# A change to a kernel

A Trainium2 kernel in Tile. Each change is traced through the code before it is run; then its result is given, and at the end why.

## The inputs

From the reference program:

~~~python
D_MODEL = 1024
BATCH = 1
SEQ = 512
DEPTH = 1
CHUNK = 64
Q_BLOCK = 128
HEAD_DIM = 64
N_HEADS_SB = 8
N_HEADS_FOX = 8
D_SB = N_HEADS_SB * HEAD_DIM
D_FOX = N_HEADS_FOX * HEAD_DIM
N_BRANCH = 2
IN_SIZES = (D_SB, D_SB, D_SB, D_SB,
            D_FOX, D_FOX, D_FOX, D_FOX,
            N_HEADS_FOX,
            N_BRANCH * D_MODEL)
D_IN = sum(IN_SIZES)
EPS = 1e-6
NEG_BIG = -1e30
N_MEM = 256
MIX_WIDTH = D_MODEL
DA_WIDTH = MIX_WIDTH // 2
CV_WIDTH = MIX_WIDTH - DA_WIDTH
DA_HEADS = 4
DA_VDIM = DA_WIDTH // DA_HEADS
DA_QKDIM = DA_VDIM // 2
ROT_DIM = DA_QKDIM // 4
ROPE_THETA = 500000.0
CV_KERNEL = 31
X_HEADS = 4
X_HEAD_DIM = D_MODEL // X_HEADS
D_FF = 2816
FFN_KERNEL = 3
Q_COLS = DA_HEADS * 2 * DA_QKDIM
K_COLS = DA_HEADS * 2 * DA_QKDIM
V_COLS = DA_HEADS * DA_VDIM
CV_COLS = 2 * CV_WIDTH
IN_COLS = Q_COLS + K_COLS + V_COLS + CV_COLS
_drawn_inputs = setup_inputs
def setup_inputs(seed=0):
    out = dict(first_inputs(seed))
    for name, value in second_inputs(seed + 1).items():
        if name != "x":
            out[name + "_2"] = value
    return out
def setup_inputs(seed=0):
    import zlib
    import numpy as np
    out = dict(_drawn_inputs(seed))
    spreads = {}
    factors = {'norm_g': 5.564,
     'b_gate': 8.0,
     'norm_mix_g_2': 3.1,
     'lam_q1_2': 8.0,
     'lam_k1_2': 2.839,
     'subln_g_2': 5.929,
     'cv_dw_b_2': 3.525,
     'cv_ln_g_2': 6.006,
     'cv_ln_b_2': 6.723,
     'norm_cross_g_2': 8.0,
     'norm_mem_g_2': 8.0,
     'norm_ffn_g_2': 3.988,
     'norm_final_g_2': 2.855}
    for name, (base, spread) in spreads.items():
        noise = np.random.default_rng([zlib.crc32(name.encode()), seed]).standard_normal(out[name].shape)
        drawn = base * np.exp(spread * noise) if base else spread * noise
        out[name] = __import__('jax').numpy.asarray(drawn.astype(out[name].dtype))
    for name, factor in factors.items():
        out[name] = (out[name] * factor).astype(out[name].dtype)
    return out
~~~

## The kernel

This version passes the check below. Parts that the changes do not touch are left out, as marked.

~~~python
from contextlib import ExitStack
import concourse.bass as bass
import concourse.tile as tile
from concourse import mybir
from concourse._compat import with_exitstack
F32 = mybir.dt.float32
F32R = mybir.dt.float32r
BF16 = mybir.dt.bfloat16
I32 = mybir.dt.int32
AF = mybir.ActivationFunctionType
ALU = mybir.AluOpType
AX = mybir.AxisListType
PSUM = bass.MemoryType.PSUM
DRAM = bass.MemoryType.DRAM
P = 128
T = 512
NT = 4
D = 1024
KD = 8
NM = 256
NF = 22
EPS = 1e-6
NEG = -1e30
LAM_INIT = 0.2
PI = 3.1415925
C2PI = (6.28125, 0.0019350051879882812, 3.019813448190689e-07)
UNITS = {}
N_UNITS = 0
def _add(name, n):
    global N_UNITS
    UNITS[name] = N_UNITS
    N_UNITS += n
for _name, _n in (
    ("shift", 8), ("scale", 8), ("mgate", 8), ("va", 4), ("za", 4), ("zb", 4), ("qa", 4), ("ka", 4),
    ("wf", 1), ("vb", 4), ("qb", 4), ("kb", 4), ("g", 16), ("osb", 4), ("ofox", 4), ("wout", 8),
    ("u2", 8), ("v2", 4), ("q2", 4), ("k2", 4), ("mk", 8), ("mv", 8), ("wo2c", 4), ("wo2a", 4), ("cq", 8), ("co", 8),
# ... lines 37 to 39 left out
VEC = {}
N_VEC = 0
def _vadd(name, n):
    global N_VEC
    VEC[name] = (N_VEC, n)
    N_VEC += n
# ... lines 46 to 52 left out
CST = {"ident": (0, 128), "freq": (128, 8), "msb": (136, 128), "mfox": (264, 128), "sel": (392, 1024)}
N_CST = 1416
START_LO = "D"
AR_BUFS = 4
B1_LO = "DP"
B2_LO = "DP"
DENSE_LO = "DP"
FFN_LO = "DP"
CONV_POOL = 7
QK_BUFS = 7
N_ZB = 3
TR_TAG = "pv"
HT_TAG = "z"
CP_BUFS = 6
END_POOL = ((1, 2, 3, 4, 5, 6), (2, 5))
END_PAIRS = (0, 2, 4, 6)
CQ_PS = "zlzlllll"
GLU_LO = "PPD"
MIX = "u0 u1 u2 u3 q0 f0 q1 f1 v1 v0 f3 b0 b1 c b3 f2 l b2"
@with_exitstack
def block_kernel(ctx, tc, wts, vec, c_row, lam_v, cst, x_t, mem_t, mem_n, pos, out):
    nc = tc.nc
    pe, act, dve, pool = nc.tensor, nc.scalar, nc.vector, nc.gpsimd
    def f32(ap):
        return ap.bitcast(F32)
    const = ctx.enter_context(tc.tile_pool(name="const", bufs=1))
    wrp = ctx.enter_context(tc.tile_pool(name="wr", bufs=3))
    whp = ctx.enter_context(tc.tile_pool(name="wh", bufs=3))
    wlp = ctx.enter_context(tc.tile_pool(name="wl", bufs=3))
    hp = ctx.enter_context(tc.tile_pool(name="h", bufs=24))
    smp = ctx.enter_context(tc.tile_pool(name="small", bufs=2))
    dramp = ctx.enter_context(tc.tile_pool(name="dram", bufs=1, space=DRAM))
    ps = ctx.enter_context(tc.tile_pool(name="ps", bufs=1, space=PSUM))
    def ps_lin(n=T):
        return ps.tile([P, n], F32, tag="lin", bufs=3, name="lin")
    def ps_z():
        return ps.tile([P, T], F32, tag="z", bufs=3, name="z")
    def ps_pv():
        return ps.tile([P, T], F32, tag="pv", bufs=1, name="pv")
    def ps_sm():
        return ps.tile([P, T], F32, tag="sm", bufs=1, name="sm")
    def htile(dt=F32R):
        return hp.tile([P, T], dt, tag="h", name="h")
    def mm(o, lhsT, rhs, start, stop):
        pe.matmul(o, lhsT=lhsT, rhs=rhs, start=start, stop=stop, skip_group_check=True)
    def load(i, n=D):
        raw = wrp.tile([P, D], F32, tag="wr", name="wr")
        nc.sync.dma_start(out=raw[:, :n], in_=wts[i, :, :n])
        return raw
    lo_on = {"D": dve, "P": pool}
    lo_seq = ["D", 0]
    def lo_engine():
        lo_seq[1] += 1
        return lo_on[lo_seq[0][lo_seq[1] % len(lo_seq[0])]]
    def split(raw, n=D):
        hi = whp.tile([P, D], F32R, tag="wh", name="wh")
        lo = wlp.tile([P, D], F32R, tag="wl", name="wl")
        act.copy(out=hi[:, :n], in_=raw[:, :n])
        lo_engine().tensor_tensor(out=lo[:, :n], in0=raw[:, :n], in1=f32(hi[:, :n]), op=ALU.subtract)
        return hi, lo
    def unit(name, j, n=D):
        return split(load(UNITS[name] + j, n), n)
    def mm3(o, wh, wl, xh, xl, start, stop):
        mm(o, wh, xh, start, False)
        mm(o, wh, xl, False, False)
        mm(o, wl, xh, False, stop)
    def lin_k(o, w, off, xs, start=True, stop=True):
        wh, wl = w
        n = len(xs)
        for j, (xh, xl) in enumerate(xs):
            c = slice(off + j * P, off + (j + 1) * P)
            mm3(o, wh[:, c], wl[:, c], xh, xl, start and j == 0, stop and j == n - 1)
    def chunk(name, c, xs, ps_=None):
        o = (ps_ or ps_lin)()
        lin_k(o, unit(name, c), 0, xs)
        return o
    def tok(name, xs, parts=(0,), ps_=None):
        banks = {p: [o(), o()] for p, o in zip(parts, ps_ or [ps_lin] * len(parts))}
        for kk in range(2):
# ... lines 132 to 143 left out
        return [banks[p] for p in parts]
    def split_sb(src, hi=None, lo=None):
        hi = htile() if hi is None else hi
        lo = htile() if lo is None else lo
        act.copy(out=hi, in_=src)
        dve.tensor_tensor(out=lo, in0=src, in1=f32(hi), op=ALU.subtract)
        return hi, lo
    def scaled_split(src, g):
        hi, lo = htile(), htile()
        act.activation(out=hi, in_=src, func=AF.Identity, scale=g)
        dve.scalar_tensor_tensor(out=lo, in0=src, scalar=g, in1=f32(hi), op0=ALU.mult, op1=ALU.subtract)
        return hi, lo
    vecs = const.tile([P, N_VEC], F32, name="vecs")
    idf = const.tile([P, P + 8], F32, name="idf")
    start = ExitStack()
    st = start.enter_context(tc.tile_pool(name="start", bufs=1))
    xt0 = st.tile([P, KD, T], F32, name="xt0")
    nc.sync.dma_start(out=vecs, in_=vec)
    nc.sync.dma_start(out=idf, in_=cst[:, :P + 8])
    def V(name, j=0, n=1):
        o = VEC[name][0] + j
        return vecs[:, o:o + n]
    def C(name):
        o, n = CST[name]
        return csts[:, o:o + n]
    ones = const.tile([P, P], F32, name="ones")
    dve.memset(ones, 1.0)
    warm = const.tile([P, 1], F32, name="warm")
# ... lines 172 to 174 left out
    identb = const.tile([P, P], BF16, name="identb")
    identr = const.tile([P, P], F32R, name="identr")
    act.copy(out=identr, in_=ident)
    msb = const.tile([P, P], BF16, name="msb")
    mfox = const.tile([P, P], BF16, name="mfox")
    def col_sums(accs):
        o = ps_sm()
        for a, acc in enumerate(accs):
            for i in range(NT):
                pe.matmul(o[:, a * NT + i:a * NT + i + 1], lhsT=acc[:, i * P:(i + 1) * P],
                          rhs=ones[:, 0:1], start=True, stop=True)
        return o[:, :len(accs) * NT]
    def rsq_v(o, v, eng=dve):
        w = o.shape[1]
        t = smp.tile([P, 16], F32, tag="rq", name="rq")[:, :w]
        act.activation(out=t, in_=v, func=AF.Sqrt)
        dve.reciprocal(out=o, in_=t)
        eng.tensor_tensor(out=t, in0=o, in1=o, op=ALU.mult)
        eng.tensor_tensor(out=t, in0=t, in1=v, op=ALU.mult)
        eng.tensor_scalar(out=t, in0=t, scalar1=-0.5, scalar2=1.5, op0=ALU.mult, op1=ALU.add)
        eng.tensor_tensor(out=o, in0=o, in1=t, op=ALU.mult)
    def rsq_bits(o, v):
        w = o.shape[1]
        y, t, g = (smp.tile([P, 16], F32, tag="rq" + n, name="rq")[:, :w] for n in "ytg")
        dve.tensor_scalar(out=y.bitcast(I32), in0=v.bitcast(I32), scalar1=1, scalar2=None,
                          op0=ALU.arith_shift_right)
        dve.tensor_scalar(out=y.bitcast(I32), in0=y.bitcast(I32), scalar1=-1, scalar2=0x5F3759DF,
                          op0=ALU.mult, op1=ALU.add)
        dve.tensor_scalar(out=g, in0=v, scalar1=-0.5, scalar2=None, op0=ALU.mult)
        for n in range(3):
            dve.tensor_tensor(out=t, in0=y, in1=y, op=ALU.mult)
            dve.tensor_tensor(out=t, in0=t, in1=g, op=ALU.mult)
            dve.scalar_tensor_tensor(out=o if n == 2 else y, in0=t, scalar=1.5, in1=y, op0=ALU.add, op1=ALU.mult)
    def rsq(o, src, n, eng=dve):
        v = smp.tile([P, 16], F32, tag="rv", name="rv")[:, :o.shape[1]]
        dve.tensor_scalar(out=v, in0=src, scalar1=1.0 / n, scalar2=EPS, op0=ALU.mult, op1=ALU.add)
        rsq_v(o, v, eng)
    def bcast_mm(col, b, nt=NT, eng=dve):
        ch = smp.tile([P, NT], F32R, tag="bch", name="bch")
        cl = smp.tile([P, NT], F32R, tag="bcl", name="bcl")
        act.copy(out=ch[:, :nt], in_=col)
        eng.tensor_tensor(out=cl[:, :nt], in0=col, in1=f32(ch[:, :nt]), op=ALU.subtract)
        for i in range(nt):
            o = b[:, i * P:(i + 1) * P]
            mm(o, ch[:, i:i + 1].to_broadcast([P, P]), identr, i == 0, False)
            mm(o, cl[:, i:i + 1].to_broadcast([P, P]), identr, False, i == nt - 1)
    def bcast(col, o, nt=NT, eng=dve):
        b = ps_sm()
        bcast_mm(col, b, nt, eng)
        act.copy(out=o, in_=b[:, :nt * P])
    def add_squares(acc, src, first, scale=1.0):
        if first:
            act.activation(out=acc, in_=src, func=AF.Square, scale=scale)
        else:
            q = smp.tile([P, T], F32, tag="sq", name="sq")
            act.activation(out=q, in_=src, func=AF.Square, scale=scale)
            pool.tensor_tensor(out=acc, in0=acc, in1=q, op=ALU.add)
    kv_d = dramp.tile([4, P, D], F32, name="kv_d")
    ma_d = dramp.tile([KD, P, T], F32, name="ma_d")
    shift = const.tile([P, KD], F32, name="shift")
    gain = const.tile([P, KD], F32, name="gain")
    mgate = const.tile([P, KD], F32, name="mgate")
    crow = st.tile([1, D], F32, name="crow")
    nc.sync.dma_start(out=crow, in_=c_row)
    cb = st.tile([P, D], F32, name="cb")
    ms = []
    mrc = st.tile([P, 2], F32, name="mrc")
    mrb = st.tile([P, NM], F32, name="mrb")
    def memory():
        mem_r = mem_t.rearrange("(k p) m -> p k m", p=P)
        msum = st.tile([P, 2], F32, name="msum")
        for j in range(2):
            raw = st.tile([P, D], F32, tag="mr", bufs=4, name="mr")
            nc.sync.dma_start(out=raw.rearrange("p (k m) -> p k m", k=4), in_=mem_r[:, 4 * j:4 * j + 4])
            for a in range(2):
                hi, lo = htile(), htile()
                src = raw[:, a * T:(a + 1) * T]
                for e in range(2):
                    k = 4 * j + 2 * a + e
                    m = slice(e * NM, (e + 1) * NM)
                    g = V("g_mem", k)
                    act.activation(out=hi[:, m], in_=src[:, m], func=AF.Identity, scale=g)
                    dve.scalar_tensor_tensor(out=lo[:, m], in0=src[:, m], scalar=g, in1=f32(hi[:, m]),
                                             op0=ALU.mult, op1=ALU.subtract)
                    ms.append((hi[:, m], lo[:, m]))
        for i in range(2):
            raw = st.tile([P, D], F32, tag="mr", bufs=4, name="mr")
            nc.sync.dma_start(out=raw, in_=mem_n[i * P:(i + 1) * P])
            act.activation(out=raw, in_=raw, func=AF.Square, accum_out=msum[:, i:i + 1])
        rsq(mrc, msum, D)
        bcast(mrc, mrb, 2)
    def mem_k(c):
        o = ps_lin()
        lin_k(o[:, :NM], unit("mk", c), 0, ms)
        q = st.tile([P, NM], F32, tag="kvo", bufs=2, name="kvo")
        dve.tensor_tensor(out=q, in0=o[:, :NM], in1=mrb, op=ALU.mult)
        nc.gpsimd.dma_start(out=kv_d[c // 4, :, (c % 4) * NM:(c % 4 + 1) * NM], in_=q)
    def mem_v(h):
        o = ps_lin()
        for kk in range(2):
            wh, wl = unit("mv", 2 * h + kk)
            for j in range(4):
                k = 4 * kk + j
                xh, xl = ms[k]
                c = slice(j * 256, (j + 1) * 256)
                for i in range(2):
                    oo = o[:, i * 256:(i + 1) * 256]
                    t = slice(i * P, (i + 1) * P)
                    mm(oo, xh[:, t], wh[:, c], k == 0 and i == 0, False)
                    mm(oo, xh[:, t], wl[:, c], False, False)
                    mm(oo, xl[:, t], wh[:, c], False, k == 7)
        for i in range(2):
            q = st.tile([P, NM], F32, tag="kvo", bufs=2, name="kvo")
            act.activation(out=q, in_=o[:, i * 256:(i + 1) * 256], func=AF.Copy, scale=mrc[:, i:i + 1])
            nc.gpsimd.dma_start(out=kv_d[2 + i, :, h * 256:(h + 1) * 256], in_=q)
    lo_seq[:] = START_LO, -1
    memory()
    for a in range(2):
        o = ps_lin()
        mm(o, ones[0:1], crow[:, a * T:(a + 1) * T], True, True)
        act.copy(out=cb[:, a * T:(a + 1) * T], in_=o)
    gain0 = st.tile([P, KD], F32, name="gain0")
    dve.scalar_tensor_tensor(out=gain0, in0=V("b_scale", 0, KD), scalar=1.0, in1=V("norm_g", 0, KD),
                             op0=ALU.add, op1=ALU.mult)
    mod = st.tile([P, 2 * KD], F32, name="mod")
    def ada(j):
        for n, name in enumerate(("shift", "scale")):
            r = st.tile([P, D], F32, tag="ar", bufs=AR_BUFS, name="ar")
            nc.sync.dma_start(out=r, in_=wts[UNITS[name] + j])
            dve.scalar_tensor_tensor(out=r, in0=r, scalar=1.0, in1=cb, op0=ALU.mult, op1=ALU.mult,
                                     accum_out=mod[:, 2 * j + n:2 * j + n + 1])
        act.activation(out=shift[:, j:j + 1], in_=mod[:, 2 * j:2 * j + 1], func=AF.Identity, bias=V("b_shift", j))
        act.activation(out=gain[:, j:j + 1], in_=mod[:, 2 * j + 1:2 * j + 2], func=AF.Identity, scale=V("norm_g", j),
                       bias=gain0[:, j:j + 1])
    def row_norm():
        cs = ps_sm()
        for k in range(KD):
            q = st.tile([P, T], F32, tag="xq", bufs=4, name="xq")
            act.activation(out=q, in_=xt0[:, k], func=AF.Square)
            for i in range(NT):
                mm(cs[:, i:i + 1], q[:, i * P:(i + 1) * P], ones[:, 0:1], k == 0 and i == 0, k == KD - 1)
        xrc = st.tile([P, NT], F32, name="xrc")
        rsq(xrc, cs[:, :NT], D)
        xrb = st.tile([P, T], F32, name="xrb")
        bcast(xrc, xrb)
        return xrb
    hs = []
    for j in range(KD):
        mem_k(j)
        if j == 0:
            for k in range(0, KD, 2):
                nc.sync.dma_start(out=xt0[:, k:k + 2], in_=x_t[k * P:(k + 2) * P].rearrange("(k p) t -> p k t", p=P))
        ada(j)
        if j == 1:
            xrb = row_norm()
        if j % 2:
            mem_v(j // 2)
    for j in range(KD):
        xk = xt0[:, j]
        dve.tensor_tensor(out=xk, in0=xk, in1=xrb, op=ALU.mult)
        act.activation(out=xk, in_=xk, func=AF.Identity, scale=gain[:, j:j + 1], bias=shift[:, j:j + 1])
        hs.append(split_sb(xk))
    csts = st.tile([P, D], F32, tag="ar", bufs=AR_BUFS, name="csts")
    nc.sync.dma_start(out=csts[:, :CST["sel"][0]], in_=cst[:, :CST["sel"][0]])
    dve.tensor_copy(out=identb, in_=ident)
    dve.tensor_copy(out=msb, in_=C("msb"))
    dve.tensor_copy(out=mfox, in_=C("mfox"))
    start.close()
    ROWS = (((0, 0),), ((1, 0), (3, 384)), ((2, 0),))
    BW = (512, 512, 256)
    COLS = (((3, 0),), ((2, 0), (0, 384)), ((1, 0),))
    E, O = slice(0, 64), slice(64, 128)
    class Lows:
        def __init__(self, ap, n=2):
            self.t, self.n = [], 0
            for j in range(n):
                le, lo = (ap.tile([P, T], F32R, name=f"kl{j}{x}") for x in "eo")
                pool.memset(f32(le[O]), 0.0)
                pool.memset(f32(lo[E]), 0.0)
                self.t.append((le, lo))
        def next(self):
            self.n += 1
            return self.t[self.n % len(self.t)]
    def qk_tiles(ap, lows, n=8):
        return [ap.tile([P, T], F32R, tag="qk", bufs=n, name="qk") for _ in range(4)] + [lows.next()]
    def q_stack(o, scale, qe, qo):
        act.activation(out=qe[E], in_=o[E], func=AF.Copy, scale=scale)
        act.activation(out=qo[O], in_=o[O], func=AF.Copy, scale=scale)
        dve.scalar_tensor_tensor(out=qe[O], in0=o[E], scalar=scale, in1=f32(qe[E]), op0=ALU.mult, op1=ALU.subtract)
        dve.scalar_tensor_tensor(out=qo[E], in0=o[O], scalar=scale, in1=f32(qo[O]), op0=ALU.mult, op1=ALU.subtract)
    def k_stack(o, ke, ko, kl):
        act.copy(out=ke[E], in_=o[E])
        act.copy(out=ko[O], in_=o[O])
        nc.sync.dma_start(out=f32(ke[O]), in_=f32(ke[E]))
        nc.sync.dma_start(out=f32(ko[E]), in_=f32(ko[O]))
        dve.tensor_tensor(out=kl[0][E], in0=o[E], in1=f32(ke[E]), op=ALU.subtract)
        dve.tensor_tensor(out=kl[1][O], in0=o[O], in1=f32(ko[O]), op=ALU.subtract)
    def row_scores(zz, i, odd, qkt, mask, first, extra=None):
        qe, qo, ke, ko, kl = qkt
        q, k = (qo, ko) if odd else (qe, ke)
        t = slice(i * P, (i + 1) * P)
        mm(zz, q[:, t], k[:, i * P:], first, False)
        mm(zz, q[:, t], kl[odd][:, i * P:], False, False)
        if extra is not None:
            sel, f = extra
            mm(zz, sel, f[:, i * P:], False, False)
        mm(zz[:, :P], identb, mask, False, True)
    def transposed(pt, ap, ps_=ps_z):
        out_ = {}
        where = {i: (b, o) for b, parts in enumerate(ROWS) for i, o in parts}
        for b, parts in enumerate(COLS):
# ... lines 386 to 391 left out
            hi = ap.tile([P, BW[b]], F32R, tag=f"th{b}", bufs=1, name="th")
            lo = ap.tile([P, BW[b]], F32R, tag=f"tl{b}", bufs=1, name="tl")
# ... lines 394 to 398 left out
    def p_tiles(ap):
        return [ap.tile([P, BW[b]], F32, tag=f"p{b}", bufs=2, name="p") for b in range(3)]
    b1 = ExitStack()
    b1p = b1.enter_context(tc.tile_pool(name="b1", bufs=1))
    gp = b1.enter_context(tc.tile_pool(name="gp", bufs=1))
    selr = gp.tile([P, 8, P], F32R, name="selr")
    sels = wrp.tile([P, D], F32, tag="wr", name="wr")
# ... lines 406 to 408 left out
    ap = at_st.enter_context(tc.tile_pool(name="att", bufs=1))
    lows = Lows(ap)
    mixed = [ps_lin, ps_z]
    def ps_mixed():
        return mixed.pop()()
    def values(name, first=False):
        v = ap.tile([P, NT, 4, 4, 64], F32R, tag="v", name="v")
# ... lines 416 to 428 left out
    def silu(name, c):
        o = chunk(name, c, hs)
        t = ap.tile([P, T], F32, tag="zs", bufs=4, name="zs")
        act.activation(out=t, in_=o, func=AF.Sigmoid)
        dve.tensor_tensor(out=t, in0=o, in1=t, op=ALU.mult)
        return t
    def qk(qn, kn, c):
        qe, qo, ke, ko, kl = qkt = qk_tiles(ap, lows)
        q_stack(chunk(qn, c, hs), 0.125, qe, qo)
        k_stack(chunk(kn, c, hs), ke, ko, kl)
        return qkt
    def head_out(v, p, odd, tt, zs):
        pv = ps_pv()
        for c in (3, 2, 1, 0):
            w = (c + 1) * P
            vs = v[:, c, p, 2 * odd:2 * odd + 2].rearrange("p a d -> p (a d)")
            mm(pv[:, :w], vs, tt[c][0], c == 3, False)
            mm(pv[:, :w], vs, tt[c][1], False, c == 0)
        r, x = (O, E) if odd else (E, O)
        y = ap.tile([P, T], F32, tag="y", bufs=2, name="y")
        act.copy(out=y[r], in_=pv[x])
        dve.tensor_tensor(out=y[r], in0=pv[r], in1=y[r], op=ALU.add)
        pool.tensor_tensor(out=zs[r], in0=zs[r], in1=y[r], op=ALU.mult)
    def stick_head(qkt, v, p, odd, zs):
        pt = p_tiles(ap)
        for b, parts in enumerate(ROWS):
# ... lines 455 to 458 left out
            om = ap.tile([P, T], F32, tag="om", bufs=2, name="om")
# ... lines 460 to 481 left out
    lamt = smp.tile([P, T], F32, tag="sq", name="lamt")
# ... lines 483 to 486 left out
    lams = smp.tile([P, 2], F32, tag="nm2", bufs=4, name="lams")
    dve.tensor_reduce(out=lams, in_=lw, axis=AX.X, op=ALU.add)
    act.activation(out=lams, in_=lams, func=AF.Exp)
    nlam = const.tile([P, 1], F32, name="nlam")
# ... lines 491 to 495 left out
    ft = gp.tile([P, T], F32, tag="f", bufs=3, name="ft")
    fm = gp.tile([P, T], F32, tag="f", bufs=3, name="fm")
    nF = gp.tile([P, T], F32R, name="nF")
# ... lines 499 to 506 left out
    fh = gp.tile([P, T], F32R, tag="f", bufs=3, name="fh")
    act.copy(out=fh, in_=fm)
# ... lines 509 to 511 left out
    def gate_chunk(c):
        o = chunk("g", c, hs)
        t = gp.tile([P, T], F32, tag="gt", bufs=8, name="gt")
        act.activation(out=t, in_=o, func=AF.Sigmoid, bias=V("b_gate", c))
        return t
    g0 = []
    def gate_ada(q):
        acc = gp.tile([P, 256], F32, tag="acc", bufs=2, name="acc")
# ... lines 520 to 532 left out
    def first_branch(j):
        w = unit("osb", j)
        for b in range(2):
            o = ps_lin()
            lin_k(o, w, b * 512, ya)
            c = 2 * j + b
            dve.tensor_tensor(out=g0[c], in0=o, in1=g0[c], op=ALU.mult)
            nc.sync.dma_start(out=ma_d[c], in_=g0[c])
    def fox_head(qkt, v, p, odd, zs):
        pt = p_tiles(ap)
        for b, parts in enumerate(ROWS):
# ... lines 544 to 547 left out
            for i, o in parts:
                zz = z[:, o:o + T - i * P]
                pp = pt[b][:, o:o + T - i * P]
                nm = smp.tile([P, 1], F32, tag="nm", bufs=4, name="nm")
                dve.reduce_max(out=nm, in_=zz, axis=AX.X, negate=True)
                sm = smp.tile([P, 1], F32, tag="smc", bufs=4, name="smc")
# ... lines 554 to 576 left out
    xr_st = ctx.enter_context(tc.tile_pool(name="xres", bufs=1, side="right"))
    xr = xr_st.tile([P, KD, T], F32, name="xr")
# ... lines 579 to 582 left out
    for j in range(4):
        w = unit("ofox", j)
        for b in range(2):
# ... lines 586 to 588 left out
            ma = gp.tile([P, T], F32, tag="f", bufs=3, name="ma")
# ... lines 590 to 593 left out
    gfm = const.tile([P, KD], F32, name="gfm")
    dve.tensor_tensor(out=gfm, in0=V("final_g", 0, KD), in1=V("g_mix", 0, KD), op=ALU.mult)
    nacc = xr_st.tile([P, 2, T], F32, name="nacc")
# ... lines 597 to 605 left out
    r1c = const.tile([P, NT], F32, name="r1c")
    r12c = const.tile([P, NT], F32, name="r12c")
    rb = xr_st.tile([P, 2, T], F32, name="rb")
    cs = col_sums([nacc[:, 0], nacc[:, 1]])
    t4 = const.tile([P, NT], F32, name="t4")
    t5 = const.tile([P, NT], F32, name="t5")
# ... lines 612 to 621 left out
    b2 = ExitStack()
    b2p = b2.enter_context(tc.tile_pool(name="b2", bufs=1))
    lo_seq[:] = B2_LO, -1
    PADW = T + 30
    cps = {}
    def glu(c):
        cp = b2p.tile([P, PADW], F32, tag="cp", bufs=CP_BUFS, name="cp")
        pool.memset(cp[:, T:], 0.0)
        oa = chunk("u2", c, us)
        ob = chunk("u2", 4 + c, us)
        sg = b2p.tile([P, T], F32, tag="cpr", bufs=2, name="sg")
        dve.tensor_tensor(out=cp[:, :T], in0=oa, in1=rb[:, 0], op=ALU.mult)
        dve.tensor_tensor(out=sg, in0=ob, in1=rb[:, 0], op=ALU.mult)
        act.activation(out=sg, in_=sg, func=AF.Sigmoid)
        pool.tensor_tensor(out=cp[:, :T], in0=cp[:, :T], in1=sg, op=ALU.mult)
        cps[c] = cp
    posi = b2p.tile([P, NT], I32, name="posi")
    nc.sync.dma_start(out=posi, in_=pos)
    posf = b2p.tile([P, NT], F32, name="posf")
    dve.tensor_copy(out=posf, in_=posi)
    ang = b2p.tile([P, NT, 8], F32, name="ang")
    rk = b2p.tile([P, NT, 8], F32, name="rk")
    rkh = b2p.tile([P, NT, 8], F32, name="rkh")
    cosb = b2p.tile([P, NT, 8], F32, name="cosb")
    sinb = b2p.tile([P, NT, 8], F32, name="sinb")
    for i in range(NT):
        dve.tensor_scalar(out=ang[:, i], in0=freq, scalar1=posf[:, i:i + 1], scalar2=None, op0=ALU.mult)
    MAGIC = 12582912.0
    def ts(o, i, a, op):
        dve.tensor_scalar(out=o, in0=i, scalar1=a, scalar2=None, op0=op)
# ... lines 652 to 665 left out
    sg8 = b2p.tile([P, 1], F32, name="sg8")
    dve.tensor_scalar(out=sg8, in0=V("subln"), scalar1=1.0 - LAM_INIT, scalar2=None, op0=ALU.mult)
    def rotated(name, half):
        res = []
        for tp, o in enumerate(tok(name, us, (half,))[0]):
# ... lines 671 to 678 left out
            ra, rb_, rc, rd = (smp.tile([P, 2, 4, 8], F32, tag="ro" + x, bufs=1, name="ro") for x in "abcd")
# ... lines 680 to 687 left out
    def head_t(qs, a):
        z = {"z": ps_z, "lin": ps_lin, "pv": ps_pv}[HT_TAG]()
        for i in range(NT):
            pe.transpose(z[:, i * P:(i + 1) * P], qs[i // 2][:, i % 2, a * P:(a + 1) * P], ident)
        return z
    v2h = b2p.tile([P, NT, T], F32R, name="v2h")
    v2l = b2p.tile([P, NT, T], F32R, name="v2l")
    def values2(half):
        for tp, o in enumerate(tok("v2", us, (half,))[0]):
            for a in range(2):
                i = 2 * tp + a
                oo = o[:, a * 256:(a + 1) * 256]
                s = (slice(None), i, slice(half * 256, half * 256 + 256))
                act.activation(out=v2h[s], in_=oo, func=AF.Copy, scale=r12c[:, i:i + 1])
                dve.scalar_tensor_tensor(out=v2l[s], in0=oo, scalar=r12c[:, i:i + 1], in1=f32(v2h[s]),
                                         op0=ALU.mult, op1=ALU.subtract)
    lows2 = Lows(b2p, 1)
    def diff_front(h, qs, ks):
        qe, qo, ke, ko, kl = qkt = qk_tiles(b2p, lows2, QK_BUFS)
        q_stack(head_t(qs, h % 2), 0.125, qe, qo)
        k_stack(head_t(ks, h % 2), ke, ko, kl)
        pt, pq = ([b2p.tile([P, BW[b]], F32, tag=f"p{b}", bufs=4, name="p") for b in range(3)] for _ in range(2))
        s0 = smp.tile([P, NT], F32, tag="s0", name="s0")
        for b, parts in enumerate(ROWS):
# ... lines 712 to 715 left out
            for i, o in parts:
                n = slice(o, o + T - i * P)
                nm = smp.tile([P, 2], F32, tag="nm2", bufs=4, name="nm2")
                s_ = smp.tile([P, 1], F32, tag="smc", bufs=4, name="smc")
# ... lines 720 to 728 left out
    def diff_back(h, pt, s0):
        tt = transposed(pt, b2p, {"z": ps_z, "lin": ps_lin, "pv": ps_pv}[TR_TAG])
        pv = ps_pv()
        for c in (3, 2, 1, 0):
            hc = slice(h * P, (h + 1) * P)
            mm3(pv[:, :(c + 1) * P], v2h[:, c, hc], v2l[:, c, hc], tt[c][0], tt[c][1], c == 3, c == 0)
        ah = b2p.tile([P, T], F32, tag="at", bufs=2, name="ah")
        aq = smp.tile([P, T], F32, tag="sq", name="aq")
        act.copy(out=ah, in_=pv)
        act.activation(out=aq, in_=pv, func=AF.Square)
        dve.scalar_tensor_tensor(out=s0, in0=s0, scalar=EPS, in1=s0, op0=ALU.mult, op1=ALU.mult)
        dve.scalar_tensor_tensor(out=s0, in0=col_sums([aq]), scalar=1.0 / P, in1=s0, op0=ALU.mult, op1=ALU.add)
        rsq_bits(s0, s0)
        ar = smp.tile([P, T], F32, tag="sq", name="ar")
        bcast(s0, ar)
        dve.tensor_tensor(out=ah, in0=ah, in1=ar, op=ALU.mult)
        return scaled_split(ah, sg8)
    cacc, csum = [], []
    def conv():
        for c in range(4):
            cp = cps[c]
            def tap(j):
                return cp[:, 30 - j:30 - j + T], V("cv_w", c * 31 + j)
            ca = b2p.tile([P, PADW], F32, tag="cp", bufs=CP_BUFS, name="ca")[:, :T]
            x_, w_ = tap(0)
            dve.tensor_scalar(out=ca, in0=x_, scalar1=w_, scalar2=V("cv_b", c), op0=ALU.mult, op1=ALU.add)
            cb_ = (rb[:, 1], nacc[:, 0])[c % 2]
            for j in range(1, 1 + CONV_POOL):
                x_, w_ = tap(j)
                if j == 1:
                    act.activation(out=cb_, in_=x_, func=AF.Copy, scale=w_)
                else:
                    pr = b2p.tile([P, T], F32, tag="cpr", bufs=2, name="cpr")
                    act.activation(out=pr, in_=x_, func=AF.Copy, scale=w_)
                    pool.tensor_tensor(out=cb_, in0=cb_, in1=pr, op=ALU.add)
            for j in range(1 + CONV_POOL, 31):
                x_, w_ = tap(j)
                dve.scalar_tensor_tensor(out=ca, in0=x_, scalar=w_, in1=ca, op0=ALU.mult, op1=ALU.add)
            dve.tensor_tensor(out=ca, in0=ca, in1=cb_, op=ALU.add)
            cacc.append(ca)
            if c == 1:
                csum.append(nacc[:, 1])
                pool.tensor_tensor(out=csum[0], in0=cacc[0], in1=ca, op=ALU.add)
            elif c == 2:
                pool.tensor_tensor(out=csum[0], in0=csum[0], in1=ca, op=ALU.add)
    y2c = []
    def layer_norm():
        lmean = ps_lin()
        pe.matmul(lmean, lhsT=ones, rhs=csum[0], start=True, stop=False)
        pe.matmul(lmean, lhsT=ones, rhs=cacc[3], start=False, stop=True)
        lvar = ps_lin()
        for c in range(4):
            dve.scalar_tensor_tensor(out=cacc[c], in0=lmean, scalar=-1.0 / T, in1=cacc[c], op0=ALU.mult, op1=ALU.add)
            q = b2p.tile([P, T], F32, tag="cpr", bufs=2, name="cpr")
            act.activation(out=q, in_=cacc[c], func=AF.Square)
            if c % 2 == 0:
                qa = q
                continue
            pool.tensor_tensor(out=qa, in0=qa, in1=q, op=ALU.add)
            for i in range(NT):
                mm(lvar[:, i:i + 1], qa[:, i * P:(i + 1) * P], ones[:, 0:1], c == 1 and i == 0, c == 3)
        muc = b2p.tile([P, NT], F32, name="muc")
        rsq(muc, lvar[:, :NT], T)
        lr = ps_lin()
        bcast_mm(muc, lr)
        for c in range(4):
            dve.tensor_tensor(out=cacc[c], in0=cacc[c], in1=lr, op=ALU.mult)
            act.activation(out=cacc[c], in_=cacc[c], func=AF.Silu, scale=V("ln_g", c), bias=V("ln_b", c))
            y2c.append(split_sb(cacc[c]))
    qk_of, fronts, heads = {}, {}, {}
    for step in MIX.split():
# ... lines 800 to 813 left out
        elif step[0] == "c":
            conv()
        elif step[0] == "l":
            layer_norm()
    y2a = [heads[h] for h in range(4)]
# ... lines 819 to 840 left out
    b3 = ExitStack()
    b3p = b3.enter_context(tc.tile_pool(name="b3", bufs=1))
    kvs = []
    for i in range(4):
        raw = wrp.tile([P, D], F32, tag="wr", name="wr")
        nc.sync.dma_start(out=raw, in_=kv_d[i])
        hi = b3p.tile([P, D], F32R, name=f"kvh{i}")
        lo = b3p.tile([P, D], F32R, name=f"kvl{i}")
        act.copy(out=hi, in_=raw)
# ... lines 850 to 852 left out
    def cross_q(h):
        qh = []
        for a in range(2):
            o = chunk("cq", 2 * h + a, us, CQ_PS[2 * h + a] == "z" and ps_z)
            qf = b3p.tile([P, T], F32, tag="qf", bufs=2, name="qf")
            dve.scalar_tensor_tensor(out=qf, in0=o, scalar=1.0 / 16.0, in1=rb[:, 0], op0=ALU.mult, op1=ALU.mult)
            hi, lo = (b3p.tile([P, T], F32R, tag="cq", bufs=8, name="cq") for _ in range(2))
            qh.append(split_sb(qf, hi=hi, lo=lo))
        return qh
    def cross_head(h, qh):
        pt = b3p.tile([P, NT, NM], F32, tag="pt", bufs=2, name="pt")
        for tp in range(2):
# ... lines 865 to 874 left out
            nm = smp.tile([P, 2], F32, tag="nm2", bufs=4, name="nm2")
            z3 = z.rearrange("p (a b) -> p a b", a=2)
            dve.reduce_max(out=nm, in_=z3, axis=AX.X, negate=True)
            sm = smp.tile([P, 2], F32, tag="sm2", bufs=4, name="sm2")
# ... lines 879 to 886 left out
        for j in range(2):
# ... lines 888 to 890 left out
            hi = b3p.tile([P, T], F32R, tag="pth", bufs=3, name="pth")
            lo = b3p.tile([P, T], F32R, tag="ptl", bufs=3, name="ptl")
# ... lines 893 to 917 left out
    b4p = b4.enter_context(tc.tile_pool(name="b4", bufs=1))
    zs = []
    lo_seq[:] = FFN_LO, -1
    def ztile(i):
        if i < 4:
            return htile()
        return b4p.tile([P, T], F32R, tag="zz", bufs=2 * (NF - 4), name="zz")
    def conv3(c):
        o = chunk("up", c, us)
        up = b4p.tile([P, T + 2], F32, tag="up", bufs=2, name="up")
        pool.memset(up[:, T:], 0.0)
        dve.tensor_tensor(out=up[:, :T], in0=o, in1=rb[:, 0], op=ALU.mult)
        r = b4p.tile([P, T], F32, tag="cv", bufs=3, name="cv")
        act.activation(out=r, in_=up[:, 2:], func=AF.Copy, scale=V("ffn_w", c * 3))
        for j in (1, 2):
            dve.scalar_tensor_tensor(out=r, in0=up[:, 2 - j:2 - j + T], scalar=V("ffn_w", c * 3 + j), in1=r,
                                     op0=ALU.mult, op1=ALU.add)
        return r
# ... lines 936 to 941 left out
        zs.append(split_sb(a, hi=hi, lo=lo))
# ... lines 943 to 954 left out
    H = T // 2
    for half in range(2):
# ... lines 957 to 962 left out
        q = smp.tile([P, T], F32, tag="sq", name="sq")[:, :H]
        act.activation(out=q, in_=xc, func=AF.Square)
        cs = ps_sm()
# ... lines 966 to 973 left out
        act.copy(out=rbt, in_=b[:, :H])
# ... lines 975 to 986 left out
def _layout(i):
    import numpy as np
    def cols(w):
        k, n = w.shape
        return w.reshape(k // P, P, n // P, P).transpose(2, 1, 0, 3).reshape(n // P, P, k)
    def halves(w):
        n = w.shape[1]
        return w.reshape(2, 4, P, n // 256, 256).transpose(3, 0, 2, 1, 4).reshape(n // 128, P, D)
    w_in, w_in2, ada, ckv = i["w_in"][0], i["w_in_2"][0], i["w_ada"][0], i["w_ckv_2"][0]
    pc = {}
# ... lines 997 to 1004 left out
        pc[n] = halves(w) if n[0] == "v" else cols(w)
# ... lines 1006 to 1009 left out
        pc[n] = w.reshape(4, 2, P, 512).transpose(0, 2, 1, 3).reshape(4, P, D)
    pc["wout"] = cols(i["w_out"][0])
    pc["u2"] = cols(w_in2[:, 1536:])
    for j, n in enumerate(["q2", "k2", "v2"]):
        pc[n] = halves(w_in2[:, j * 512:(j + 1) * 512])
    pc["cq"] = cols(i["w_cq_2"][0])
    pc["co"] = cols(i["w_co_2"][0])
# ... lines 1017 to 1023 left out
    wts = np.zeros((N_UNITS, P, D), np.float32)
    for n, w in pc.items():
        wts[UNITS[n]:UNITS[n] + len(w)] = w
    vec = np.zeros((P, N_VEC), np.float32)
    def put(name, v):
        o, n = VEC[name]
        vec[:, o:o + n] = v.reshape(n, P).T
# ... lines 1031 to 1054 left out
    cst = np.zeros((P, N_CST), np.float32)
# ... lines 1056 to 1062 left out
    return {
        "wts": wts, "vec": vec, "c_row": i["c"], "lam": np.ascontiguousarray(lam), "cst": cst,
        "x_t": np.ascontiguousarray(i["x"][0, ::-1].T),
        "mem_t": np.ascontiguousarray(i["mem_2"][0].T),
        "mem_n": i["mem_2"][0],
        "pos": np.ascontiguousarray(i["positions_2"][0, ::-1].reshape(NT, P).T),
    }
def _build(arrays):
    import concourse.bacc as _bacc
    nc = _bacc.Bacc("TRN2", target_bir_lowering=False, num_devices=1)
    ins, args = {}, []
    for name, a in arrays.items():
        ins[f"in_{name}"] = a
        args.append(nc.dram_tensor(f"in_{name}", a.shape, mybir.dt.from_np(a.dtype), kind="ExternalInput").ap())
    args.append(nc.dram_tensor("out_0", (D, T), F32, kind="ExternalOutput").ap())
    with tile.TileContext(nc, schedule_with_timeline_sim=True) as tc:
        block_kernel(tc, *args)
    return nc, ins
def kernel(**inputs):
    import numpy as np
    from concourse.bass_utils import run_bass_kernel_spmd as _run
    nc, ins = _build(_layout({k: np.asarray(v) for k, v in inputs.items()}))
    r = _run(nc, [ins], core_ids=[0])
    return np.ascontiguousarray(r.results[0]["out_0"].T[::-1])[None]
~~~

## The check

Each version is built for the chip and then run in the instruction-level simulator with its race detector on. The run must end, and the outputs must be finite and agree with the reference within bounds. A version can fail by a data race, a semaphore race, a deadlock, NaN or inf, wrong values, a read of memory that it has not written, or a refusal by the build. The simulator fills memory that was never written with NaN and refuses most reads of bytes that still belong to an earlier tile. Tile gives a tile its slot at its first write; tiles of one tag take their slots in the order in which the code first writes them, while other ready work may be reordered; a deadlock over slots is found when the kernel is built.

## Change 1, to the kernel above

~~~diff
--- before.py
+++ after.py
@@ -24,6 +24,7 @@
 LAM_INIT = 0.2
 PI = 3.1415925
 C2PI = (6.28125, 0.0019350051879882812, 3.019813448190689e-07)
+CV_UNITS = 1
 UNITS = {}
 N_UNITS = 0
 def _add(name, n):
@@ -33,7 +34,7 @@
 for _name, _n in (
     ("shift", 8), ("scale", 8), ("mgate", 8), ("va", 4), ("za", 4), ("zb", 4), ("qa", 4), ("ka", 4),
     ("wf", 1), ("vb", 4), ("qb", 4), ("kb", 4), ("g", 16), ("osb", 4), ("ofox", 4), ("wout", 8),
-    ("u2", 8), ("v2", 4), ("q2", 4), ("k2", 4), ("mk", 8), ("mv", 8), ("wo2c", 4), ("wo2a", 4), ("cq", 8), ("co", 8),
+    ("u2", 8), ("cd", 4 * CV_UNITS), ("v2", 4), ("q2", 4), ("k2", 4), ("mk", 8), ("mv", 8), ("wo2c", 4), ("wo2a", 4), ("cq", 8), ("co", 8),
     ("up", 44), ("down", 24),
 ):
     _add(_name, _n)
@@ -52,14 +53,17 @@
     _vadd(_name, _n)
 CST = {"ident": (0, 128), "freq": (128, 8), "msb": (136, 128), "mfox": (264, 128), "sel": (392, 1024)}
 N_CST = 1416
-START_LO = "D"
-AR_BUFS = 4
+START_LO = "DP"
+AR_BUFS = 8
 B1_LO = "DP"
-B2_LO = "DP"
+B2_LO = "P"
+SPIN = (6, 8)
+FRONT = ("k0 k1 n o0 o1 x0 k2 o2 x2 k3 o3 x4 x6 v0 a0 k4 o4 a1 k5 o5 r v1 a2 k6 o6 a3 k7 o7 h0 h1 a4 v2 h2 a5 a6 v3 "
+         "h3 h4 a7 h5 h6 h7")
 DENSE_LO = "DP"
 FFN_LO = "DP"
-CONV_POOL = 7
-QK_BUFS = 7
+CONV_POOL = 9
+QK_BUFS = 6
 N_ZB = 3
 TR_TAG = "pv"
 HT_TAG = "z"
@@ -68,9 +72,9 @@
 END_PAIRS = (0, 2, 4, 6)
 CQ_PS = "zlzlllll"
 GLU_LO = "PPD"
-MIX = "u0 u1 u2 u3 q0 f0 q1 f1 v1 v0 f3 b0 b1 c b3 f2 l b2"
+MIX = "u0 q0 f0 c0 u1 q1 f1 c1 v1 v0 u2 f3 b0 c2 u3 b1 c3 b3 f2 l b2"
 @with_exitstack
-def block_kernel(ctx, tc, wts, vec, c_row, lam_v, cst, x_t, mem_t, mem_n, pos, out):
+def block_kernel(ctx, tc, wts, vec, c_row, lam_v, cst, x_t, mem_t, pos, out):
     nc = tc.nc
     pe, act, dve, pool = nc.tensor, nc.scalar, nc.vector, nc.gpsimd
     def f32(ap):
@@ -86,9 +90,9 @@
     def ps_lin(n=T):
         return ps.tile([P, n], F32, tag="lin", bufs=3, name="lin")
     def ps_z():
-        return ps.tile([P, T], F32, tag="z", bufs=3, name="z")
+        return psz.tile([P, T], F32, tag="z", bufs=3, name="z")
     def ps_pv():
-        return ps.tile([P, T], F32, tag="pv", bufs=1, name="pv")
+        return psz.tile([P, T], F32, tag="pv", bufs=1, name="pv")
     def ps_sm():
         return ps.tile([P, T], F32, tag="sm", bufs=1, name="sm")
     def htile(dt=F32R):
@@ -177,8 +181,8 @@
     act.copy(out=identr, in_=ident)
     msb = const.tile([P, P], BF16, name="msb")
     mfox = const.tile([P, P], BF16, name="mfox")
-    def col_sums(accs):
-        o = ps_sm()
+    def col_sums(accs, ps_=None):
+        o = (ps_ or ps_sm)()
         for a, acc in enumerate(accs):
             for i in range(NT):
                 pe.matmul(o[:, a * NT + i:a * NT + i + 1], lhsT=acc[:, i * P:(i + 1) * P],
@@ -218,8 +222,8 @@
             o = b[:, i * P:(i + 1) * P]
             mm(o, ch[:, i:i + 1].to_broadcast([P, P]), identr, i == 0, False)
             mm(o, cl[:, i:i + 1].to_broadcast([P, P]), identr, False, i == nt - 1)
-    def bcast(col, o, nt=NT, eng=dve):
-        b = ps_sm()
+    def bcast(col, o, nt=NT, eng=dve, ps_=None):
+        b = (ps_ or ps_sm)()
         bcast_mm(col, b, nt, eng)
         act.copy(out=o, in_=b[:, :nt * P])
     def add_squares(acc, src, first, scale=1.0):
@@ -234,18 +238,27 @@
     shift = const.tile([P, KD], F32, name="shift")
     gain = const.tile([P, KD], F32, name="gain")
     mgate = const.tile([P, KD], F32, name="mgate")
+    stp = start.enter_context(tc.tile_pool(name="stp", bufs=1, space=PSUM))
+    cb = stp.tile([P, D], F32, name="cb")
+    xrb = stp.tile([P, T], F32, name="xrb")
+    idle = stp.tile([P, T], F32, name="idle")
+    zeros = st.tile([P, T], BF16, name="zeros")
+    pool.memset(zeros, 0.0)
+    def spin(n):
+        for _ in range(n):
+            pe.matmul(idle, lhsT=zeros[:, :P], rhs=zeros, start=True, stop=True, skip_group_check=True)
     crow = st.tile([1, D], F32, name="crow")
     nc.sync.dma_start(out=crow, in_=c_row)
-    cb = st.tile([P, D], F32, name="cb")
-    ms = []
+    spin(SPIN[0])
+    ms, raws = [], []
     mrc = st.tile([P, 2], F32, name="mrc")
     mrb = st.tile([P, NM], F32, name="mrb")
     def memory():
         mem_r = mem_t.rearrange("(k p) m -> p k m", p=P)
-        msum = st.tile([P, 2], F32, name="msum")
         for j in range(2):
-            raw = st.tile([P, D], F32, tag="mr", bufs=4, name="mr")
+            raw = st.tile([P, D], F32, tag="mr", bufs=2, name="mr")
             nc.sync.dma_start(out=raw.rearrange("p (k m) -> p k m", k=4), in_=mem_r[:, 4 * j:4 * j + 4])
+            raws.append(raw)
             for a in range(2):
                 hi, lo = htile(), htile()
                 src = raw[:, a * T:(a + 1) * T]
@@ -257,16 +270,24 @@
                     dve.scalar_tensor_tensor(out=lo[:, m], in0=src[:, m], scalar=g, in1=f32(hi[:, m]),
                                              op0=ALU.mult, op1=ALU.subtract)
                     ms.append((hi[:, m], lo[:, m]))
+    def memory_norm():
+        for raw in raws:
+            act.activation(out=raw, in_=raw, func=AF.Square)
+        s = raws[0]
+        pool.tensor_tensor(out=s, in0=s, in1=raws[1], op=ALU.add)
+        pool.tensor_tensor(out=s[:, :T], in0=s[:, :T], in1=s[:, T:], op=ALU.add)
+        pool.tensor_tensor(out=s[:, :NM], in0=s[:, :NM], in1=s[:, NM:T], op=ALU.add)
+        o = ps_sm()
         for i in range(2):
-            raw = st.tile([P, D], F32, tag="mr", bufs=4, name="mr")
-            nc.sync.dma_start(out=raw, in_=mem_n[i * P:(i + 1) * P])
-            act.activation(out=raw, in_=raw, func=AF.Square, accum_out=msum[:, i:i + 1])
-        rsq(mrc, msum, D)
+            mm(o[:, i:i + 1], s[:, i * P:(i + 1) * P], ones[:, 0:1], True, True)
+        rsq(mrc, o[:, :2], D)
         bcast(mrc, mrb, 2)
     def mem_k(c):
         o = ps_lin()
         lin_k(o[:, :NM], unit("mk", c), 0, ms)
-        q = st.tile([P, NM], F32, tag="kvo", bufs=2, name="kvo")
+        return o
+    def mem_k_out(c, o):
+        q = st.tile([P, NM], F32, tag="kvo", bufs=4, name="kvo")
         dve.tensor_tensor(out=q, in0=o[:, :NM], in1=mrb, op=ALU.mult)
         nc.gpsimd.dma_start(out=kv_d[c // 4, :, (c % 4) * NM:(c % 4 + 1) * NM], in_=q)
     def mem_v(h):
@@ -284,19 +305,19 @@
                     mm(oo, xh[:, t], wl[:, c], False, False)
                     mm(oo, xl[:, t], wh[:, c], False, k == 7)
         for i in range(2):
-            q = st.tile([P, NM], F32, tag="kvo", bufs=2, name="kvo")
+            q = st.tile([P, NM], F32, tag="kvo", bufs=4, name="kvo")
             act.activation(out=q, in_=o[:, i * 256:(i + 1) * 256], func=AF.Copy, scale=mrc[:, i:i + 1])
             nc.gpsimd.dma_start(out=kv_d[2 + i, :, h * 256:(h + 1) * 256], in_=q)
     lo_seq[:] = START_LO, -1
     memory()
     for a in range(2):
-        o = ps_lin()
-        mm(o, ones[0:1], crow[:, a * T:(a + 1) * T], True, True)
-        act.copy(out=cb[:, a * T:(a + 1) * T], in_=o)
+        mm(cb[:, a * T:(a + 1) * T], ones[0:1], crow[:, a * T:(a + 1) * T], True, True)
+    spin(SPIN[1])
     gain0 = st.tile([P, KD], F32, name="gain0")
     dve.scalar_tensor_tensor(out=gain0, in0=V("b_scale", 0, KD), scalar=1.0, in1=V("norm_g", 0, KD),
                              op0=ALU.add, op1=ALU.mult)
     mod = st.tile([P, 2 * KD], F32, name="mod")
+    xacc = st.tile([P, T], F32, name="xacc")
     def ada(j):
         for n, name in enumerate(("shift", "scale")):
             r = st.tile([P, D], F32, tag="ar", bufs=AR_BUFS, name="ar")
@@ -306,40 +327,50 @@
         act.activation(out=shift[:, j:j + 1], in_=mod[:, 2 * j:2 * j + 1], func=AF.Identity, bias=V("b_shift", j))
         act.activation(out=gain[:, j:j + 1], in_=mod[:, 2 * j + 1:2 * j + 2], func=AF.Identity, scale=V("norm_g", j),
                        bias=gain0[:, j:j + 1])
+    def load_x(k):
+        nc.sync.dma_start(out=xt0[:, k:k + 2], in_=x_t[k * P:(k + 2) * P].rearrange("(k p) t -> p k t", p=P))
+        for i in (k, k + 1):
+            if i == 0:
+                act.activation(out=xacc, in_=xt0[:, 0], func=AF.Square)
+                continue
+            q = st.tile([P, T], F32, tag="xq", bufs=3, name="xq")
+            act.activation(out=q, in_=xt0[:, i], func=AF.Square)
+            pool.tensor_tensor(out=xacc, in0=xacc, in1=q, op=ALU.add)
     def row_norm():
-        cs = ps_sm()
-        for k in range(KD):
-            q = st.tile([P, T], F32, tag="xq", bufs=4, name="xq")
-            act.activation(out=q, in_=xt0[:, k], func=AF.Square)
-            for i in range(NT):
-                mm(cs[:, i:i + 1], q[:, i * P:(i + 1) * P], ones[:, 0:1], k == 0 and i == 0, k == KD - 1)
         xrc = st.tile([P, NT], F32, name="xrc")
-        rsq(xrc, cs[:, :NT], D)
-        xrb = st.tile([P, T], F32, name="xrb")
-        bcast(xrc, xrb)
-        return xrb
-    hs = []
-    for j in range(KD):
-        mem_k(j)
-        if j == 0:
-            for k in range(0, KD, 2):
-                nc.sync.dma_start(out=xt0[:, k:k + 2], in_=x_t[k * P:(k + 2) * P].rearrange("(k p) t -> p k t", p=P))
-        ada(j)
-        if j == 1:
-            xrb = row_norm()
-        if j % 2:
-            mem_v(j // 2)
-    for j in range(KD):
+        rsq(xrc, col_sums([xacc]), D)
+        bcast_mm(xrc, xrb)
+    def token_h(j):
         xk = xt0[:, j]
         dve.tensor_tensor(out=xk, in0=xk, in1=xrb, op=ALU.mult)
         act.activation(out=xk, in_=xk, func=AF.Identity, scale=gain[:, j:j + 1], bias=shift[:, j:j + 1])
         hs.append(split_sb(xk))
+    hs, ko = [], {}
+    for step in FRONT.split():
+        n = int(step[1:] or 0)
+        if step[0] == "k":
+            ko[n] = mem_k(n)
+        elif step[0] == "o":
+            mem_k_out(n, ko.pop(n))
+        elif step[0] == "v":
+            mem_v(n)
+        elif step[0] == "x":
+            load_x(n)
+        elif step[0] == "a":
+            ada(n)
+        elif step[0] == "h":
+            token_h(n)
+        elif step[0] == "n":
+            memory_norm()
+        elif step[0] == "r":
+            row_norm()
     csts = st.tile([P, D], F32, tag="ar", bufs=AR_BUFS, name="csts")
     nc.sync.dma_start(out=csts[:, :CST["sel"][0]], in_=cst[:, :CST["sel"][0]])
     dve.tensor_copy(out=identb, in_=ident)
     dve.tensor_copy(out=msb, in_=C("msb"))
     dve.tensor_copy(out=mfox, in_=C("mfox"))
     start.close()
+    psz = ctx.enter_context(tc.tile_pool(name="psz", bufs=1, space=PSUM))
     ROWS = (((0, 0),), ((1, 0), (3, 384)), ((2, 0),))
     BW = (512, 512, 256)
     COLS = (((3, 0),), ((2, 0), (0, 384)), ((1, 0),))
@@ -737,40 +768,45 @@
         act.copy(out=ah, in_=pv)
         act.activation(out=aq, in_=pv, func=AF.Square)
         dve.scalar_tensor_tensor(out=s0, in0=s0, scalar=EPS, in1=s0, op0=ALU.mult, op1=ALU.mult)
-        dve.scalar_tensor_tensor(out=s0, in0=col_sums([aq]), scalar=1.0 / P, in1=s0, op0=ALU.mult, op1=ALU.add)
+        dve.scalar_tensor_tensor(out=s0, in0=col_sums([aq], ps_lin), scalar=1.0 / P, in1=s0, op0=ALU.mult, op1=ALU.add)
         rsq_bits(s0, s0)
         ar = smp.tile([P, T], F32, tag="sq", name="ar")
-        bcast(s0, ar)
+        bcast(s0, ar, ps_=ps_lin)
         dve.tensor_tensor(out=ah, in0=ah, in1=ar, op=ALU.mult)
         return scaled_split(ah, sg8)
     cacc, csum = [], []
-    def conv():
-        for c in range(4):
-            cp = cps[c]
-            def tap(j):
-                return cp[:, 30 - j:30 - j + T], V("cv_w", c * 31 + j)
-            ca = b2p.tile([P, PADW], F32, tag="cp", bufs=CP_BUFS, name="ca")[:, :T]
-            x_, w_ = tap(0)
-            dve.tensor_scalar(out=ca, in0=x_, scalar1=w_, scalar2=V("cv_b", c), op0=ALU.mult, op1=ALU.add)
-            cb_ = (rb[:, 1], nacc[:, 0])[c % 2]
-            for j in range(1, 1 + CONV_POOL):
-                x_, w_ = tap(j)
-                if j == 1:
-                    act.activation(out=cb_, in_=x_, func=AF.Copy, scale=w_)
-                else:
-                    pr = b2p.tile([P, T], F32, tag="cpr", bufs=2, name="cpr")
-                    act.activation(out=pr, in_=x_, func=AF.Copy, scale=w_)
-                    pool.tensor_tensor(out=cb_, in0=cb_, in1=pr, op=ALU.add)
-            for j in range(1 + CONV_POOL, 31):
-                x_, w_ = tap(j)
-                dve.scalar_tensor_tensor(out=ca, in0=x_, scalar=w_, in1=ca, op0=ALU.mult, op1=ALU.add)
-            dve.tensor_tensor(out=ca, in0=ca, in1=cb_, op=ALU.add)
-            cacc.append(ca)
-            if c == 1:
-                csum.append(nacc[:, 1])
-                pool.tensor_tensor(out=csum[0], in0=cacc[0], in1=ca, op=ALU.add)
-            elif c == 2:
-                pool.tensor_tensor(out=csum[0], in0=csum[0], in1=ca, op=ALU.add)
+    NPE = 8 * CV_UNITS
+    def conv(c):
+        cp = cps[c]
+        def tap(j):
+            return cp[:, 30 - j:30 - j + T], V("cv_w", c * 31 + j)
+        xh, xl = (b2p.tile([P, PADW], F32R, tag=t, bufs=1, name=t) for t in ("cph", "cpl"))
+        split_sb(cp, xh, xl)
+        cz = ps_sm()
+        for g in range(CV_UNITS):
+            lin_k(cz, unit("cd", CV_UNITS * c + g), 0,
+                  [(xh[:, 30 - j:30 - j + T], xl[:, 30 - j:30 - j + T]) for j in range(8 * g, 8 * g + 8)],
+                  start=g == 0, stop=g == CV_UNITS - 1)
+        cb_ = (rb[:, 1], nacc[:, 0])[c % 2]
+        for j in range(31 - CONV_POOL, 31):
+            x_, w_ = tap(j)
+            if j == 31 - CONV_POOL:
+                act.activation(out=cb_, in_=x_, func=AF.Identity, scale=w_, bias=V("cv_b", c))
+            else:
+                pr = b2p.tile([P, T], F32, tag="cpr", bufs=2, name="cpr")
+                act.activation(out=pr, in_=x_, func=AF.Copy, scale=w_)
+                pool.tensor_tensor(out=cb_, in0=cb_, in1=pr, op=ALU.add)
+        for j in range(NPE, 31 - CONV_POOL):
+            x_, w_ = tap(j)
+            dve.scalar_tensor_tensor(out=cz, in0=x_, scalar=w_, in1=cz, op0=ALU.mult, op1=ALU.add)
+        ca = b2p.tile([P, PADW], F32, tag="cp", bufs=CP_BUFS, name="ca")[:, :T]
+        dve.tensor_tensor(out=ca, in0=cz, in1=cb_, op=ALU.add)
+        cacc.append(ca)
+        if c == 1:
+            csum.append(nacc[:, 1])
+            pool.tensor_tensor(out=csum[0], in0=cacc[0], in1=ca, op=ALU.add)
+        elif c == 2:
+            pool.tensor_tensor(out=csum[0], in0=csum[0], in1=ca, op=ALU.add)
     y2c = []
     def layer_norm():
         lmean = ps_lin()
@@ -812,7 +848,7 @@
         elif step[0] == "b":
             heads[n] = diff_back(*fronts[n])
         elif step[0] == "c":
-            conv()
+            conv(n)
         elif step[0] == "l":
             layer_norm()
     y2a = [heads[h] for h in range(4)]
@@ -1010,6 +1046,11 @@
         pc[n] = w.reshape(4, 2, P, 512).transpose(0, 2, 1, 3).reshape(4, P, D)
     pc["wout"] = cols(i["w_out"][0])
     pc["u2"] = cols(w_in2[:, 1536:])
+    cd = np.zeros((4, CV_UNITS, P, 8, P), np.float32)
+    w = i["cv_dw_w_2"][0].reshape(31, 4, P)
+    for k in range(8 * CV_UNITS):
+        cd[:, k // 8, np.arange(P), k % 8, np.arange(P)] = w[k]
+    pc["cd"] = cd.reshape(-1, P, D)
     for j, n in enumerate(["q2", "k2", "v2"]):
         pc[n] = halves(w_in2[:, j * 512:(j + 1) * 512])
     pc["cq"] = cols(i["w_cq_2"][0])
@@ -1064,7 +1105,6 @@
         "wts": wts, "vec": vec, "c_row": i["c"], "lam": np.ascontiguousarray(lam), "cst": cst,
         "x_t": np.ascontiguousarray(i["x"][0, ::-1].T),
         "mem_t": np.ascontiguousarray(i["mem_2"][0].T),
-        "mem_n": i["mem_2"][0],
         "pos": np.ascontiguousarray(i["positions_2"][0, ::-1].reshape(NT, P).T),
     }
 def _build(arrays):
~~~

### Trace

1. The diff, hunk by hunk.
- `CV_UNITS = 1`, and `("cd", 4 * CV_UNITS)` after `u2`: four more weight units; later offsets shift.
- Constants: `AR_BUFS` 4→8, `START_LO` "DP", `B2_LO` "P", `SPIN`, `FRONT`, `CONV_POOL` 7→9, `QK_BUFS` 7→6, new `MIX`.
- The signature and the input dict drop `mem_n`.
- `ps_z` and `ps_pv` draw from `psz`, opened after `start.close()`.
- `col_sums` and `bcast` gain `ps_`.
- `stp`, a PSUM pool with `cb`, `xrb`, `idle`; `zeros`; `spin`.
- `memory` keeps two `mr` tiles; `memory_norm` is new; `mem_k` splits in two; `kvo` has 4 slots.
- `load_x`, `xacc`, `row_norm`, `token_h`, and the `FRONT` loop.
- `diff_back` takes `lin` banks instead of `sm`.
- `conv(c)`: taps on PE and DVE summed in `cz`, those on ScalarE/Pool in `cb_`, the two joined in `ca`, with new tiles `cph` and `cpl`.
- `_layout` builds `cd`.

2. PSUM banks. In the start phase `ps` holds `lin` 3 and `sm` 1, so 4 banks. `cb` is 1024 fp32 = 4 KiB = 2 banks, `xrb` 1, `idle` 1: 4 more, 8 in all. After `start.close()` `psz` needs 3 + 1 = 4, again 8. Does anything printed call `ps_z` before `psz` is bound? `mem_k` and `mem_v` use `ps_lin`, the norms use `ps_sm`, and `cb` and `xrb` are direct tiles. No early call is printed.

3. Operands of `stp`. `mm(cb[:, a * T:(a + 1) * T], ...)` writes one bank per matmul. `ada` reads `in1=cb` with `r` in SBUF, one PSUM input; the Trainium skill's PSUM page limits VectorE to one tensor input from PSUM, which holds. `token_h` reads `in1=xrb`, `in0=xk` in SBUF: also one. `idle` takes bf16 `zeros` after `pool.memset(zeros, 0.0)`, and nobody reads it.

4. `xrb` accumulation. `bcast_mm` starts only at i = 0 and then covers columns 0–511 in four slices; the later slices meet cleared bits and overwrite, then their `cl` matmul adds. The bank belongs to `xrb` alone, so no other start can clear it.

5. `memory_norm`. Each `raw` is [128, 4×256]. After squaring, `s` += raws[1] folds k and k+4; the 512 fold leaves two groups; the 256 fold leaves one column per memory token. Matmul with `ones[:, 0:1]` sums the partitions: 8 × 128 = 1024 terms, matching `rsq(mrc, o[:, :2], D)`. Is `raw` squared before `memory` has read it? `memory()` is traced first and Tile orders the overwrite behind those reads. The two `mr` slots hold exactly the two live tiles. The next `sm` tile, in `bcast`, follows rsq's read of `o`.

6. `FRONT` by hand. k0, k1 hold two of three `lin` banks; n uses `sm`; o0, o1 read `mrb` after n wrote it. v0 follows n, so `mrc` is ready. x0, x2, x4, x6 all precede r, so `xacc` has eight squares; x0 writes it first. h0 follows a0 and r; h4 follows a4; h5 and h6 follow a5 and a6; h7 follows a7. All eight k, o, a, h and four v appear. The string pieces join at "v3 " + "h3". `int(step[1:] or 0)` accepts "n" and "r". The `h` tag has 8 tiles in `ms` and 16 in `hs`: 24 of 24.

7. Space. Start: `cb` −4, `mr` −8, `xq` −2, `xrb` −2, `ar` +16, `kvo` +2, `xacc` +2, `zeros` +1 = about +5 KiB. The printed start tiles come to about 74 KiB beside 84 KiB of weight and `h` pools and small constants: well short of the limit. In b2, two 542 × 4 = 2168-byte tiles come in and one 2048-byte `qk` slot goes: +2288 bytes. The b2 total also needs `N_VEC`, whose table is left out, so it is not formed here; this stays a residual risk.

8. The conv weights. `cd[:, k // 8, np.arange(P), k % 8, np.arange(P)]` has adjacent advanced indices, giving (4, 128), the shape of `w[k]`. Unit c has diag(w[j]) at columns 128j. `lin_k` pairs block j with `xh[:, 30 - j:30 - j + T]`, the same window as `tap(j)`. The `reshape(31, 4, P)` presumes tap-major storage; the line putting `cv_w` is left out, so that is not settled here.

9. Tap coverage. PE 0–7, DVE `range(8, 22)`, ScalarE/Pool 22–30: 8 + 14 + 9 = 31, each once. Bias moves to the Identity activation at j = 22. Windows end at 30 + 512 = 542 = PADW for j = 0. Columns 512–541 are set by `pool.memset(cp[:, T:], 0.0)` and `split_sb` copies all 542, so no unwritten byte is read.

10. `cz` on VectorE. `out=cz, in1=cz` is fp32 PSUM with `in0` in SBUF: legal dtype, one PSUM input. Tile's same-bank tracking orders PE's last matmul before DVE. `cz` sits in `sm`, whose one slot passes to the next conv after `ca` is written; `diff_back` left `sm`, so it does not contend there.

11. c0 now precedes u1–u3, q1, f1, v1, v0, f3, b0, b1. `glu` reads `rb[:, 0]`; `values2` reads `r12c`; fronts and backs already followed conv in the old order (f2, b3, b2). `rotated` is partly left out; its tokens lie on partitions, where a column like `r12c` fits.

12. The `cp` ring, 6 slots: cp0, ca0, cp1, ca1, cp2, ca2 fill it; cp3 takes cp0's slot, free after c0; ca3 takes cp1's, free after c1. All four `ca` live to `layer_norm`. No cycle.

13. `qk` with 6 slots: f1's qe, qo take slots 5 and 6; ke, ko wait for f0's scores, which are earlier work. The f and b order is unchanged: f0 f1 f3 b0 b1 b3 f2 b2. The `s0` tag has 2 slots, so f3's `s0` may await b0. Does b0 now await f3? Its new `lin` tiles queue behind u2's chunks, which come before f3 in `MIX`, and c2 is after b0. No new edge leads from f3 to b0. In `l`, `lmean`, `lvar`, `lr` take the three `lin` banks and release before b2's turn.

14. Inputs. The dict order wts, vec, c_row, lam, cst, x_t, mem_t, pos matches the new signature, and `cd` has 4 units of [128, 1024], equal to its reservation.

15. Weighing. No certain fault emerges. The riskiest new access is VectorE's in-place sum on `cz` after the PE taps, closed by `lin_k(cz, ...)` writing all 512 columns of a bank it owns. Residual doubts are b2 space and the stored order of the tap weights. The forecast is a pass.

Verdict before the run: it passes the check (chance of passing: 82 in 100).

### Result

The version passed the check. It also gave the right result on a Trainium2 chip.

## Why change 1 passed

A near version deadlocked:

~~~text
DeadlockException: Deadlock detected!
Tile mr_132 (needed by I-133, InstDMACopy from kernel.py::260) is waiting for a slot of tag 'mr' (without tag= or offset=, a tile's tag is its name) of pool 'start' (bufs=1); all of that tag's slots are held by mr_118.
Tile wr_425 (needed by I-426, InstDMACopy from kernel.py::104) is waiting for a slot of tag 'wr' (without tag= or offset=, a tile's tag is its name) of pool 'wr' (bufs=3); all of that tag's slots are held by wr_302, wr_350, wr_380.
[cut]
~~~

From that version to this one:

~~~diff
--- before.py
+++ after.py
@@ -25,5 +25,5 @@
 PI = 3.1415925
 C2PI = (6.28125, 0.0019350051879882812, 3.019813448190689e-07)
-CV_UNITS = 2
+CV_UNITS = 1
 UNITS = {}
 N_UNITS = 0
@@ -57,5 +57,5 @@
 AR_BUFS = 8
 B1_LO = "DP"
-B2_LO = "DP"
+B2_LO = "P"
 SPIN = (6, 8)
 FRONT = ("k0 k1 n o0 o1 x0 k2 o2 x2 k3 o3 x4 x6 v0 a0 k4 o4 a1 k5 o5 r v1 a2 k6 o6 a3 k7 o7 h0 h1 a4 v2 h2 a5 a6 v3 "
@@ -63,5 +63,5 @@
 DENSE_LO = "DP"
 FFN_LO = "DP"
-CONV_POOL = 7
+CONV_POOL = 9
 QK_BUFS = 6
 N_ZB = 3
@@ -257,5 +257,5 @@
         mem_r = mem_t.rearrange("(k p) m -> p k m", p=P)
         for j in range(2):
-            raw = st.tile([P, D], F32, name="mr")
+            raw = st.tile([P, D], F32, tag="mr", bufs=2, name="mr")
             nc.sync.dma_start(out=raw.rearrange("p (k m) -> p k m", k=4), in_=mem_r[:, 4 * j:4 * j + 4])
             raws.append(raw)
~~~

The easiest place to break is the lifetime of the two memory tiles. `memory()` now appends each `raw` to `raws`, and `memory_norm()` later squares both and runs `pool.tensor_tensor(out=s, in0=s, in1=raws[1], op=ALU.add)` with `s = raws[0]`. Both tiles must therefore be live together. `raw = st.tile([P, D], F32, tag="mr", bufs=2, name="mr")` gives them two slots.

The near version wrote `st.tile([P, D], F32, name="mr")` in a pool opened with `bufs=1`. Both loop trips share the tag `mr`, now with one slot. The message says that mr_132, needed by DMA I-133, waits while mr_118 holds it. mr_118 is released only after all its accessors, among them the first add in `memory_norm()`, and that add also reads the second tile, which cannot be loaded: a cycle. The `wr` line is likely a consequence: matmuls need every pair in `ms`, so weight tiles back up.

The rule, that a tag's tiles share its slots and a slot frees after all accessors, comes from the tile framework, with the default tag and slot count printed in the message. The other differing hunks (`CV_UNITS`, `B2_LO`, `CONV_POOL`) do not touch `mr`.

In the starting kernel `bufs=4` covered four `mr` tiles, none kept for a later function. The present version also gave the right result on the chip.

The trace in hindsight. The forecast was right. Step 5 decided it: "The two `mr` slots hold exactly the two live tiles", which is the count that the near version broke, though step 15 ranked the `cz` sum as the riskiest access instead. The recounts agree: 4 + 4 PSUM banks, 8 + 16 = 24 `h` tiles, 8 + 14 + 9 = 31 taps, and 2 × 2168 − 2048 = 2288 bytes.

Two doubts rested on left-out lines: the b2 space total in step 7 and the tap-major storage in step 8. The pass settles both for this version. Steps 11 and 13 also leaned on partly printed `rotated` and `diff_front`; the run shows no fault there.

To carry over. When a change keeps tiles of one tag in a list for a later instruction that reads them together, count how many are live at once and compare that with the tag's `bufs`, taking the pool's default where none is given.
